# A change to a kernel

A Trainium2 kernel in raw Bass. Each change is traced through the code before it is run; then its result is given, and at the end why.

## The inputs

From the reference program:

~~~python
D_MODEL = 1024
BATCH = 1
SEQ = 512
DEPTH = 1
DEC_BATCH = 8
DEC_SEQ = 1
PAST_LEN = 2048
PAGE_SIZE = 128
NSA_HEADS = 8
NSA_KV_HEADS = 2
NSA_HD = 64
NSA_GROUP = NSA_HEADS // NSA_KV_HEADS
NSA_SCALE = NSA_HD ** -0.5
CMP_BLOCK = 32
CMP_STRIDE = 16
CMP_HID = 128
SEL_BLOCK = 64
SEL_TOP = 16
WINDOW = 512
SEL_Q_BLOCK = 64
WIN_Q_BLOCK = 128
FORCE_SCORE = 1e9
GDN_HEADS = 4
GDN_DK = 128
GDN_DV = 128
CONV_W = 4
GDN_CHUNK = 64
MEM_TOKENS = 256
MEM_HEADS = 4
MEM_HD = 128
MEM_SCALE = MEM_HD ** -0.5
D_FF = 4 * D_MODEL
ROPE_THETA = 10000.0
EPS = 1e-6
Q_NSA = NSA_HEADS * NSA_HD
KV_NSA = NSA_KV_HEADS * NSA_HD
GDN_QK = GDN_HEADS * GDN_DK
GDN_V = GDN_HEADS * GDN_DV
CONV_DIM = 2 * GDN_QK + GDN_V
MEM_Q = MEM_HEADS * MEM_HD
N_BRANCH = 3
IN_SPLITS = (Q_NSA, 6 * KV_NSA, 3 * NSA_HEADS, CONV_DIM, GDN_HEADS, GDN_HEADS, GDN_V, MEM_Q, N_BRANCH * D_MODEL)
IN_DIM = sum(IN_SPLITS)
kernel_name = 'hybrid_nsa_gdn_memory_decoder_step'
~~~

The reference program's inputs, by name, type and shape:

~~~text
x_prompt: float32 [1, 512, 1024]
x_sample: float32 [8, 1, 1024]
cache_cmp_kv: float32 [160, 128, 2, 2, 64]
cache_sel_kv: float32 [160, 128, 2, 2, 64]
cache_win_kv: float32 [8, 512, 2, 2, 64]
state_gdn: float32 [8, 4, 128, 128]
state_gdn_conv: float32 [8, 3, 1536]
cache_mem_kv: float32 [8, 256, 2, 4, 128]
page_table: int32 [8, 16]
mem_prompt: float32 [1, 256, 1024]
g_mix: float32 [1024]
w_in: float32 [1024, 6944]
nsa_q_norm: float32 [64]
nsa_k_norm: float32 [3, 64]
cmp_pe: float32 [2, 32, 64]
cmp_w1: float32 [2, 2048, 128]
cmp_w2: float32 [2, 128, 64]
gdn_conv_w: float32 [4, 1536]
gdn_A_log: float32 [4]
gdn_dt_bias: float32 [4]
gdn_o_norm: float32 [128]
g_mem: float32 [1024]
w_mem_kv: float32 [1024, 1024]
mem_q_norm: float32 [128]
mem_k_norm: float32 [128]
w_br_nsa: float32 [512, 1024]
w_br_gdn: float32 [512, 1024]
w_br_mem: float32 [512, 1024]
w_out: float32 [1024, 1024]
g_ffn: float32 [1024]
w_ff1: float32 [1024, 4096]
w_ff2: float32 [4096, 1024]
~~~

## The kernel

This version passes the check below. Parts that the changes do not touch are left out, as marked.

~~~python
from contextlib import ExitStack
import numpy as np
import concourse.bass as bass
from concourse import mybir
F32 = mybir.dt.float32
I32 = mybir.dt.int32
F32R = mybir.dt.float32r
ALU = mybir.AluOpType
ACT = mybir.ActivationFunctionType
AX = mybir.AxisListType.X
P = 128
DM = 1024
SEQ = 512
NB = 8
NT = SEQ + NB
TT = SEQ // P
HALF = NT // 2
WCOLS = 256
WM = WCOLS // P
# ... lines 20 to 23 left out
NH, NG, HD = 8, 2, 64
HPG = NH // NG
CB, CS = 32, 16
NCMP = PAST // CS - 1
PCMP = SEQ // CS - 1
NSEL = PAST // 64 + 1
WIN = 512
GH, GD = 4, 128
MT, MH, MD = 256, 4, 128
CONV = 3 * GH * GD
CC = CONV // P
# ... lines 35 to 81 left out
    at, off = {}, 0
    for k, v in parts.items():
        at[k] = (off, v.shape[1])
# ... lines 85 to 94 left out
class Count:
    def __init__(self, sem):
        self.sem, self.n = sem, 0
    def inc(self, ins, k=1):
        ins.then_inc(self.sem, k)
        self.n += k
        return self.n
class Chain(Count):
    def __init__(self, sem, eng):
        super().__init__(sem)
        self.eng = eng
    def step(self, ins):
        self.inc(ins)
        self.eng.wait_ge(self.sem, self.n)
class Steps:
    def __init__(self, sem, names):
        self.sem, self.names, self.n = sem, names, 0
    def done(self, ins, name, t):
        assert self.names[self.n % len(self.names)] == name and self.n // len(self.names) == t, (name, t, self.n)
        ins.then_inc(self.sem, 1)
        self.n += 1
    def wait(self, eng, name, t):
        if t >= 0:
            eng.wait_ge(self.sem, t * len(self.names) + self.names.index(name) + 1)
class Kernel:
# ... lines 120 to 124 left out
        n, at = -(-int(np.prod(shape[1:])) // 8) * 8, self.words // 8 * 8
# ... lines 126 to 132 left out
    def sb(self, name, shape):
        n, at = -(-int(np.prod(shape[1:])) // 8) * 8, 0
        for a, b in sorted(self.taken.values()):
            if at + n <= a:
                break
            at = max(at, b)
        assert at + n <= self.words and name not in self.taken, (name, at, n, self.taken)
        self.taken[name] = (at, at + n)
        return self.view(name, shape, F32)
    def view(self, name, shape, dtype):
        self.tensors += 1
        t = self.nc.alloc_sbuf_tensor_at(f"{name}_{self.tensors}", shape, dtype, offset=self.base + 4 * self.taken[name][0])
        return t[tuple(slice(0, n) for n in shape)]
# ... lines 146 to 152 left out
    def sem(self, name):
# ... lines 154 to 169 left out
    def C(self, name, a=None, b=None):
        off, n = self.const_at[name]
        a, b = a or 0, n if b is None else b
        return self.consts[:, off + a:off + b]
    def build(self):
        nc = self.nc
        with self.stack:
# ... lines 177 to 181 left out
            self.ps = self.stack.enter_context(nc.psum_tensor("ps", [P, 8, 512], F32))
            self.consts = self.sb("consts", [P, sum(n for _, n in self.const_at.values())])
            self.gcol = self.sb("gcol", [P, 104])
            self.w_loaded = [self.sem(f"w_loaded{i}") for i in range(2)]
            self.w_high, self.w_split = self.sem("w_high"), self.sem("w_split")
            self.x_split = Count(self.sem("x_split"))
            self.issued, self.splits, self.loaded_at = 0, 0, []
            self.acc = self.sem("acc")
# ... lines 190 to 193 left out
            self.vecs_loaded = self.sem("vecs_loaded")
# ... lines 195 to 207 left out
        n, at = self.issued, 0
# ... lines 209 to 225 left out
        cut = lambda x: x[n % 2][:, 0:chunks, 0:width]
# ... lines 227 to 233 left out
    def split_acts(self, dve, x, high, low):
        self.x_split.n += 1
        ins = self.high_low(dve, x, high, low, self.x_split.sem, self.x_split.n)
# ... lines 237 to 246 left out
    def stage_compress(self):
        nc, I, ps = self.nc, self.I, self.ps
# ... lines 249 to 252 left out
        self.vc = self.sb_high("vc", [P, NB, P])
        NCH, J, NP = PAGE // CS, CS // 2, NB * PAGES
# ... lines 255 to 268 left out
        x_tok = [self.view("vc", [P, DM], F32)] + [self.sb(f"x_tok{i}", [P, DM]) for i in range(1, XB)]
# ... lines 270 to 280 left out
        XT = [self.sb(f"XT{i}", [P, 2, J, NG, NP]) for i in range(4)]
        HK = [self.sb(f"HK{i}", [P, NG, NP]) for i in range(2)]
        HV = self.sb("HV", [P, NG, NB, NCH, PAGES])
        S = self.sem
# ... lines 285 to 294 left out
        with nc.Block() as block:
# ... lines 296 to 327 left out
            def _(pe):
# ... lines 329 to 332 left out
                pe.transpose(ps[:, 7, 0:104], vrow[:, :], self.C("ident")[0:104, 0:104]).then_inc(gains_turned, 1)
# ... lines 334 to 451 left out
            def _(dve):
# ... lines 453 to 457 left out
                dve.tensor_scalar(ptS[:, :], self.C("seqrow"), ptF[:, :], None, ALU.mult).then_inc(counted, 1)
                dve.wait_ge(gains_turned, 1)
                dve.tensor_scalar(self.sel_rows[:, :], ps[:, 7, 104:104 + NB], float(P // PAGES), self.C("piece"), ALU.mult, ALU.add).then_inc(sel_numbered, 1)
# ... lines 461 to 468 left out
                def norm_recip(c):
                    at, k = slice(groups[c][0], groups[c][-1] + 1), 1 if c == 0 else 2
                    dve.wait_ge(n_root, k)
                    dve.reciprocal(ss[:, at], ss[:, at]).then_inc(n_rstd, 1)
# ... lines 473 to 476 left out
                def norm_gain(i, h):
                    R, ((full, _, _), t, g) = x_of[i][1], norm_dst[i]
                    dve.wait_ge(n_turned, 2 * i + h + 1)
                    dve.tensor_tensor(full[:, 4 * h:4 * h + 4, t:t + R], ps[:, 7, :].rearrange("p (c t) -> p c t", c=4)[:, :, 0:R],
                                      self.gcol[:, g + 4 * h:g + 4 * h + 4].unsqueeze(2).broadcast_to([P, 4, R]), ALU.mult).then_inc(n_kept, 1)
# ... lines 482 to 508 left out
                for h in range(2):
                    dve.wait_ge(v_ready, h + 1)
                    dve.tensor_copy(self.vc[:, 4 * h:4 * h + 4, :].rearrange("p b n -> p (b n)"), ps[:, 6 + h, :]).then_inc(k_kept, 1)
                dve.wait_ge(k_kept, NCH + 2)
                dve.wait_ge(self.x_split.sem, self.x_split.n)
# ... lines 514 to 516 left out
    def norm_stage_setup(self, tag):
        n = dict(ss=self.sb("ss", [P, 8]), xn=[self.sb(f"xn{i}", [P, DM]) for i in range(2)],
                 junk=self.sb("nj", [P, DM]),
                 squares=self.sem("squares" + tag), mean=self.sem("mean" + tag), root=self.sem("root" + tag),
                 rstd=self.sem("rstd" + tag), scaled=self.sem("scaled" + tag), turned=self.sem("turned" + tag), kept=self.sem("kept" + tag))
# ... lines 522 to 535 left out
    def norm_dve(self, dve, srcs, parts):
        n, ps = self.n, self.ps
# ... lines 538 to 541 left out
        dve.reciprocal(n["ss"][:, :], n["ss"][:, :]).then_inc(n["rstd"], 1)
        dve.wait_ge(n["rstd"], 1)
        for i in range(len(srcs) + 1):
# ... lines 545 to 549 left out
            if i:
                _, R, dst, g = srcs[i - 1]
                for h in range(2):
                    dve.wait_ge(n["turned"], 2 * (i - 1) + h + 1)
                    b = (2 * (i - 1) + h) % 4
                    dve.tensor_tensor(dst[:, 4 * h:4 * h + 4, :], ps[:, b, :].rearrange("p (c t) -> p c t", c=4)[:, :, 0:R],
                                      self.gcol[:, g + 4 * h:g + 4 * h + 4].unsqueeze(2).broadcast_to([P, 4, R]), ALU.mult).then_inc(n["kept"], 1)
# ... lines 557 to 559 left out
        n, ps = self.n, self.ps
# ... lines 561 to 571 left out
        n, at = self.issued, 0
# ... lines 573 to 580 left out
    def stage_inputs(self):
        nc, I, O, ps, W = self.nc, self.I, self.O, self.ps, WCOLS
        w_in, ident = I["w_in"], self.C("ident")
        self.mem_kv = mem_kv = self.sb("mem_kv", [P, 2, 2 * MH * MD])
        self.proj = proj = self.sb("proj", [P, TT + 1, TOKCOLS])
# ... lines 586 to 621 left out
        at = [0.0]
# ... lines 623 to 637 left out
        self.qT, self.kT = (mh[:, 4 * NT * i:4 * NT * (i + 1)].rearrange("p (c t) -> p c t", t=NT) for i in range(2))
# ... lines 639 to 652 left out
        bufT, tmp, cs = self.sb("bufT", [P, CC, 3 * NB]), self.sb("ctmp", [P, 2, CC, NB]), self.sb("csum", [P, CC, NB])
        tmp2, nega = self.sb("gtmp", [P, 3, (TT + 1) * GH]), self.sb("nega", [P, GH])
        self.u_dram = [nc.dram_tensor("scratch_u" + x, (P, KC, NT), F32, kind="Internal").ap() for x in ("high", "low")]
        S = self.local_sem
# ... lines 657 to 703 left out
        with nc.Block() as block:
# ... lines 705 to 744 left out
            def heads_dve(dve, ch):
# ... lines 746 to 755 left out
                for g in groups:
                    D = HD if g in "qk" else MD
                    for t in range(row_tiles[g]):
# ... lines 759 to 761 left out
                        dve.tensor_reduce(sums(g, t), x.rearrange("p (h d) -> p h d", d=D), AX, ALU.add).then_inc(summed, 1)
# ... lines 763 to 770 left out
                    for t in range(row_tiles[g]):
# ... lines 772 to 781 left out
                        if g == "q":
# ... lines 783 to 785 left out
                            over = lambda a: a.unsqueeze(1).broadcast_to([R, NH, a.shape[1]])
                        else:
# ... lines 788 to 790 left out
                            over = lambda a: a.unsqueeze(1).unsqueeze(1).broadcast_to([R, 3, NG, a.shape[1]])
# ... lines 792 to 812 left out
            def conv_dve(dve, ch):
# ... lines 814 to 872 left out
                dve.tensor_tensor(graw[:, :, SEQ:NT], cs[:, :, :], tmp[:, 0], ALU.add).then_inc(convd, 1)
# ... lines 874 to 879 left out
            def _(sp):
# ... lines 881 to 895 left out
                for i, name in enumerate(("cmp", "sel", "win")):
                    c = C_KV + 256 * i
                    sp.dma_start(O["p_" + name][0].rearrange("(t p) v g d -> p t (v g d)", p=P), proj[:, 0:TT, c:c + 256]).then_inc(stored, 16)
                    sp.dma_start(O["s_" + name][:, WIN - 1 if name == "win" else 0].rearrange("b v g d -> b (v g d)"), proj[0:NB, TT, c:c + 256]).then_inc(stored, 16)
# ... lines 900 to 904 left out
            def _(pool):
                pool.memset(self.qblk[:, :, :], 0.0).then_inc(zeroed, 1)
                pool.memset(qbd[:, :, :], 0.0).then_inc(zeroed, 1)
                for k, u in enumerate(samples):
# ... lines 909 to 912 left out
                    pool.tensor_tensor(proj[0:NB, TT, a:a + n], parts[:, 0, 0:n], parts[:, 1, 0:n], ALU.add).then_inc(s_whole, 1)
            @block.tensor
            def _(pe):
# ... lines 916 to 921 left out
                def dense():
                    last = -1
                    for u, (n, kind, x, N, a) in enumerate(units):
# ... lines 925 to 944 left out
                        else:
                            X = M if kind == "mem" else U
# ... lines 947 to 994 left out
            def _(act):
                def dense():
                    for u in range(NU):
                        if by_act[u]:
# ... lines 999 to 1008 left out
                            act.copy(out_of(u), acc_of(u)).then_inc(kept[0], 1)
# ... lines 1010 to 1026 left out
                def sides():
# ... lines 1028 to 1033 left out
                    act.copy(proj[0:NB, TT, C_GN:C_GN + 32], o[0:NB, TT]).then_inc(side_kept, 1)
                    for g in groups:
                        for t in range(row_tiles[g]):
# ... lines 1037 to 1047 left out
                            act.copy(dst, o[:, :].rearrange("p (c t) -> p c t", c=4)[:, :, 0:R]).then_inc(side_kept, 1)
# ... lines 1049 to 1052 left out
                    act.copy(self.knT[:, :, :], o[:, NH * NB:(NH + 2) * NB].rearrange("p (h b) -> p h b", h=2)).then_inc(side_kept, 1)
                    act.wait_ge(chain, ready["k", TT])
                    act.dma_start(buf[:, :], I["state_gdn_conv"].rearrange("b j c -> (b j) c")).then_inc(buf_in, 16)
                    for i in range(3):
                        yield key_conv[0] + 4.6 + i
                        act.copy(bufT[:, 4 * i:4 * i + 4, :], take(("buf", i)).rearrange("p (c t) -> p c t", c=4)[:, :, 0:3 * NB]).then_inc(side_kept, 1)
                    for i in range(3):
# ... lines 1060 to 1063 left out
                        act.copy(newc[:, 512 * i:512 * i + 512], o[0:3 + NB, :]).then_inc(side_kept, 1)
                def conv():
# ... lines 1066 to 1070 left out
                    act.activation(tmp2[:, 1, :], tmp2[:, 1, :], ACT.Exp, scale=-1.0).then_inc(gact, 1)
                    act.activation(nega[:, :], self.V("gdn_A_log"), ACT.Exp).then_inc(gact, 1)
# ... lines 1073 to 1089 left out
    def delta_setup(self):
        S = self.local_sem
# ... lines 1092 to 1111 left out
    def delta_pe(self, pe, t):
        L, b, p, v, a, g2, key, ps, cT = self.LEVELS, self.d, self.d_pe, self.d_dve, self.d_act, self.d_pool, self.delta_key, self.ps, self.cT
        tok, ident, state = slice(t * P, (t + 1) * P), self.C("ident"), self.d["state"]
# ... lines 1115 to 1136 left out
        for name, n, after in (("qn", 1, "qn"), ("qe", 2, "qe"), ("kn", 0, "vb"), ("kb", 3, "kd")):
# ... lines 1138 to 1148 left out
        for l in range(1, L):
# ... lines 1150 to 1155 left out
            v.wait(pe, f"XT{l - 1}", t)
# ... lines 1157 to 1161 left out
        v.wait(pe, f"XT{L - 1}", t)
# ... lines 1163 to 1180 left out
    def delta_act(self, act, t):
        L, b, p, v, a, g2, key = self.LEVELS, self.d, self.d_pe, self.d_dve, self.d_act, self.d_pool, self.delta_key
        sc, so, sq = b["sc"], b["so"], b["sq"]
        bank = lambda n: self.ps[:, 4 + n, :].rearrange("p (h d) -> p h d", h=GH)
        yield key(t, 0)
        v.wait(act, "sc", t)
# ... lines 1187 to 1197 left out
        for name, n in (("qn", 1), ("qe", 2), ("kn", 0), ("kb", 3)):
            p.wait(act, "t" + name, t)
            a.done(act.copy(b[name + "T"][:, :, :], bank(n)), name + "T", t)
        for l in range(1, L):
# ... lines 1202 to 1205 left out
            a.done(act.copy(b["Y"][:, :, :], bank(3)), f"Y{l}", t)
# ... lines 1207 to 1211 left out
        a.done(act.copy(b["vn"][:, :, :], bank(3)), "vn", t)
# ... lines 1213 to 1217 left out
    def delta_dve(self, dve, ch, t):
        L, b, p, v, a, g2, key = self.LEVELS, self.d, self.d_pe, self.d_dve, self.d_act, self.d_pool, self.delta_key
        DEC, DL, LAST, ED, EDL, EL, RQ, RK, RQE, RKB, RKBE, RKD = range(12)
        sc, so, sq, state, beta, ident, ps = b["sc"], b["so"], b["sq"], b["state"], self.beta[:, t, :], self.C("ident"), self.ps
        bank = lambda n: ps[:, 4 + n, :].rearrange("p (h d) -> p h d", h=GH)
        bc = lambda x: x.unsqueeze(2).broadcast_to([P, GH, P])
        heads = lambda x: x.unsqueeze(1).broadcast_to([P, GH, P])
        X, XT, Am = b["X"], b["XT"], b["Am"]
        yield key(t, 0)
        p.wait(dve, "dec", t)
        ch.inc(dve.tensor_copy(sc[:, DEC, :], ps[:, 5, 0:GH]))
        ch.step(dve.tensor_copy(sc[:, LAST, :], ps[:, 5, GH:2 * GH]))
        v.done(dve.tensor_tensor(sc[:, DL, :], sc[:, LAST, :], sc[:, DEC, :], ALU.subtract), "sc", t)
        for h in range(GH):
            ins = dve.tensor_scalar(b["E"][:, h, :], ps[:, 4, h * P:(h + 1) * P], sc[:, DEC, h:h + 1], 0.0, ALU.subtract, ALU.min)
            if h < GH - 1:
                ch.inc(ins)
        dve.wait_ge(ch.sem, ch.n)
# ... lines 1236 to 1238 left out
        ch.step(dve.tensor_reduce(sc[:, RQ:RK + 1, :].rearrange("p a h -> p (a h)"), sq[:, :, :], AX, ALU.add))
        v.done(dve.tensor_scalar(sc[:, RQ:RK + 1, :], sc[:, RQ:RK + 1, :], EPS, None, ALU.add), "ss", t)
        a.wait(dve, "rt", t)
        ch.step(dve.reciprocal(sc[:, RQ:RK + 1, :], sc[:, RQ:RK + 1, :]))
        ch.inc(dve.tensor_tensor(sc[:, RKB, :], sc[:, RK, :], beta, ALU.mult))
        ch.step(dve.tensor_scalar(sc[:, RQ, :], sc[:, RQ, :], float(GD) ** -0.5, None, ALU.mult))
        ch.inc(dve.tensor_tensor(sc[:, RQE, :], sc[:, RQ, :], sc[:, ED, :], ALU.mult))
        ch.inc(dve.tensor_tensor(sc[:, RKBE, :], sc[:, RKB, :], sc[:, ED, :], ALU.mult))
        v.done(dve.tensor_tensor(sc[:, RKD, :], sc[:, RK, :], sc[:, EDL, :], ALU.mult), "rt", t)
        dve.wait_ge(ch.sem, ch.n)
        v.wait(dve, "rt", t)
        yield key(t, 2)
        for name, n, r in (("qn", 2, RQ), ("qe", 2, RQE), ("kn", 3, RK), ("kb", 3, RKB), ("vb", 0, None), ("kbe", 3, RKBE), ("kd", 3, RKD)):
            if name == "vb":
                p.wait(dve, "tv", t)
            v.done(dve.tensor_tensor(b[name][:, :, :], bank(n), bc(beta if r is None else sc[:, r, :]), ALU.mult), name, t)
# ... lines 1255 to 1262 left out
        v.done(dve.tensor_tensor(Am[0][:, :, :], b["AT"][:, :, :], heads(self.C("levels", 0, P)), ALU.mult), "Am0", t)
        v.wait(dve, "Am0", t)
        v.done(dve.tensor_tensor(XT[0][:, :, :], heads(ident), Am[0][:, :, :], ALU.subtract), "XT0", t)
        p.wait(dve, "Y0", t)
        v.done(dve.scalar_tensor_tensor(X[0][:, :, :], bank(3), -1.0, heads(ident), ALU.mult, ALU.add), "X0", t)
        v.wait(dve, "X0", t)
        for l in range(1, L):
            yield key(t, 4.5 + l)
            x, xt, y, yt = X[(l + 1) % 2], XT[(l + 1) % 2], X[l % 2], XT[l % 2]
# ... lines 1272 to 1275 left out
            v.done(dve.scalar_tensor_tensor(yt[:, :, :], bank(1), -1.0, xt[:, :, :], ALU.mult, ALU.add), f"XT{l}", t)
            v.wait(dve, f"XT{l}", t)
        yield key(t, 12)
        a.wait(dve, "sqo", t)
        ch.step(dve.tensor_reduce(so[:, :], sq[:, 0:GH, :], AX, ALU.add))
# ... lines 1281 to 1284 left out
        else:
            ch.step(dve.tensor_tensor(state[:, :, :], state[:, :, :], bc(sc[:, EL, :]), ALU.mult))
            v.done(dve.tensor_tensor(state[:, :, :], state[:, :, :], bank(1), ALU.add), "state", t)
        a.wait(dve, "ro", t)
        ch.step(dve.reciprocal(so[:, :], so[:, :]))
        v.done(dve.tensor_tensor(sq[:, 0:GH, :], bank(0), bc(so), ALU.mult), "out", t)
        v.wait(dve, "out", t)
    def delta_pool(self, pool, t):
        L, b, p, v, a, g2, key = self.LEVELS, self.d, self.d_pe, self.d_dve, self.d_act, self.d_pool, self.delta_key
        sq, proj = b["sq"], self.proj
        heads = lambda x: x.unsqueeze(1).broadcast_to([P, GH, P])
        yield key(t, 1)
        a.wait(pool, "E", t)
        g2.done(pool.tensor_tensor(b["E"][:, :, :], b["E"][:, :, :], heads(self.C("upper")), ALU.mult), "e2", t)
        for l in range(1, L):
# ... lines 1300 to 1308 left out
            g2.done(pool.tensor_tensor(b["Am"][l % 2][:, :, :], b["AT"][:, :, :], heads(self.C("levels", l * P, (l + 1) * P)), ALU.mult), f"Am{l}", t)
        yield key(t, 12)
        z = proj[:, t, tok_col(C_Z):tok_col(C_Z) + GH * GD].rearrange("p (h d) -> p h d", d=GD)
# ... lines 1312 to 1315 left out
    def stage_prompt_mixers(self):
        assert SEQ // 64 <= 16 and SEQ <= WIN
        nc, I, O, ps, proj = self.nc, self.I, self.O, self.ps, self.proj
        self.ring_filled = 1
        self.qmpad = self.sb_high("qmpad", [P, NB, MH, 32])
        self.compress_setup()
        self.ring = [self.view("w1", [P, PAGES * 256], F32)]
        self.filled = [self.sem(f"e_slot{k}") for k in range(7)]
        XT, HT = self.sb("XT", [P, 4, SEQ // 2]), self.sb("HT", [P, 2, 2, PCMP])
# ... lines 1325 to 1333 stand in the diff
        w_loaded = S("d_w")
        turned, kept, gelu, small_ready, small_kept = (S("d_" + x) for x in ("turned", "kept", "gelu", "small", "smallkept"))
        gates, zeroed, stored = S("d_gates"), S("d_zeroed"), S("d_stored")
        c_s, c_max, c_exp, c_p, c_t, c_tk, c_o, c_done, c_chain = (S("dc_" + x) for x in ("s", "max", "exp", "p", "t", "tk", "o", "done", "chain"))
        s_ready, nmax, p_ready, pt_ready, pt_kept, o_ready, o_done, v_chain = (S("u_" + x) for x in (
            "scores", "max", "exp", "turned", "kept", "out", "done", "chain"))
        hid0 = 2 * NB
        ident = self.C("ident")
        query = lambda qt: slice(qt * P, (qt + 1) * P)
        pairs = []
        for qt in range(TT):
            for i in range(NH // 2):
                for br in range(2):
                    pairs.append((br, qt, 2 * i))
                if i % 2 == 0:
                    pairs.append((2, qt, i))
        NU = len(pairs)
# ... lines 1351 to 1361 stand in the diff
                return [self.mem_kv[:, c, MH * MD + (h + a) * MD:MH * MD + (h + a + 1) * MD] for c in range(MT // P)]
            vcol = C_KV + 256 * (br + 1) + P + h // HPG * HD
            return [proj[:, c, vcol:vcol + HD] for c in range(qt + 1)]
        with nc.Block() as block:
            def cmp_pe(pe):
                yield 0
                for q in range(2):
                    for c in range(4):
# ... lines 1370 to 1376 stand in the diff
                    for m in range(CB // 2):
# ... lines 1378 to 1384 stand in the diff
                        pe.matmul(ps[half * HD:half * HD + HD, 0, g * 32:g * 32 + PCMP], self.w2[:, 0, :], HT[:, 0, g, :], start=True, stop=True)
# ... lines 1386 to 1414 stand in the diff
                    if u:
                        pe.wait_ge(p_ready, 2 * u)
                    for a in range(2):
                        if br == 2:
                            q, k = self.qmT[:, h + a, query(qt)], self.kmT[:, h + a, :]
                        else:
                            lo = a * HD
                            q, k = self.qT[lo:lo + HD, h // 2, query(qt)], self.kT[lo:lo + HD, br * NG + h // HPG, 0:(qt + 1) * P]
                        ins = pe.matmul(ps[:, a, 0:tiles_of(u) * P], q, k, start=True, stop=True)
                    ins.then_inc(s_ready, 1)
                def turn(u, r):
# ... lines 1426 to 1429 left out
                    for a in (range(2) if rounds_of(u) == 1 else (r,)):
                        for c in range(n):
                            at = (a * n if rounds_of(u) == 1 else 0) + c
                            ins = pe.transpose(ps[:, 2, at * P:(at + 1) * P], Pb[u % 2][:, a, c * P:(c + 1) * P], ident)
# ... lines 1434 to 1444 left out
                pe.wait_ge(c_done, TT)
# ... lines 1446 to 1457 left out
                        turn(u - 1, 1)
            @block.tensor
            def _(pe):
                by_key(cmp_pe(pe), pair_pe(pe), *(self.delta_pe(pe, t) for t in range(TT)))
            def cmp_act(act):
                yield 0
                for t in range(TT + 1):
# ... lines 1465 to 1485 stand in the diff
                    act.wait_ge(nmax, u + 1)
                    if u >= 2:
                        act.wait_ge(pt_ready, round0[u - 1])
                    if u >= 4:
                        act.wait_ge(o_done, u - 3)
                    for a in range(2):
                        act.activation(Pb[u % 2][:, a, 0:n], ps[:, a, 0:n], ACT.Exp, bias=nm[:, u % 2, a:a + 1],
                                       accum_out=rs[:, u % 4, a:a + 1]).then_inc(p_ready, 1)
                def keep(u, r):
# ... lines 1495 to 1499 left out
                    act.copy(PTb[u % 2][:, r * n:r * n + w], ps[:, 2, 0:w]).then_inc(pt_kept, 1)
# ... lines 1501 to 1513 left out
            def cmp_dve(dve, ch):
                yield 4
                for q in range(2):
                    dve.wait_ge(turned, q + 1)
                    for g in range(NG):
                        bank = ps[g * HD:(g + 1) * HD, q, :].rearrange("p (c v t e) -> p c v t e", c=2, v=2, e=2)
                        for e in range(2):
# ... lines 1521 to 1551 stand in the diff
                    s = ps[:, 0:2, 0:n]
                    dve.wait_ge(s_ready, u + 1)
                    if pairs[u][0] < 2:
                        ch.step(dve.tensor_tensor(s[:, :, n - P:n], s[:, :, n - P:n], self.C("causal").unsqueeze(1).broadcast_to([P, 2, P]), ALU.add))
                    dve.tensor_reduce(nm[:, u % 2, :], s, AX, ALU.max, negate=True).then_inc(nmax, 1)
                def finish(u):
                    br, qt, h = pairs[u]
                    dve.wait_ge(o_ready, u + 1)
                    ch.step(dve.reciprocal(rg[:, :], rs[:, u % 4, :]))
                    if br == 2:
                        c = tok_col(C_QM) + h * MD
                        dve.tensor_tensor(proj[:, qt, c:c + 2 * MD].rearrange("p (a d) -> p a d", a=2), ps[:, 3, 0:2 * MD].rearrange("p (a d) -> p a d", a=2),
                                          rg.unsqueeze(2).broadcast_to([P, 2, MD]), ALU.mult).then_inc(o_done, 1)
                        return
                    ch.step(dve.tensor_tensor(rg[:, :], rg[:, :], self.gate[:, qt, 3 * h + 1 + br:3 * h + 5 + br:3], ALU.mult))
                    for a in range(2):
                        dst = proj[:, qt, (h + a) * HD:(h + a + 1) * HD]
                        ins = dve.scalar_tensor_tensor(dst, ps[:, 3, a * HD:(a + 1) * HD], rg[:, a:a + 1], dst, ALU.mult, ALU.add)
                        if a == 0:
                            ch.inc(ins)
                    dve.wait_ge(ch.sem, ch.n)
                    ins.then_inc(o_done, 1)
                yield beat(0, 0)
                dve.wait_ge(c_done, TT)
# ... lines 1576 to 1582 left out
                        dve.wait_ge(o_done, u - 1)
            @block.vector
            def _(dve):
                c_ch, u_ch, g_ch = Chain(c_chain, dve), Chain(v_chain, dve), Chain(self.d_chain, dve)
                dve.tensor_copy(self.cTs[:, :, :], self.cT[:, :, SEQ:NT])
                by_key(cmp_dve(dve, c_ch), pair_dve(dve, u_ch), *(self.delta_dve(dve, g_ch, t) for t in range(TT)))
            def gather_pool(pool):
                yield 0
# ... lines 1591 to 1597 stand in the diff
            def _(pool):
                by_key(gather_pool(pool), *(self.delta_pool(pool, t) for t in range(TT)))
            @block.sync
            def _(sp):
                for v in range(2):
                    for h in range(2):
                        sp.dma_start(self.w1[:, v, 8 * h:8 * h + 8, :], I["cmp_w1"].rearrange("v (m p) f -> v p m f", p=P)[v, :, 8 * h:8 * h + 8]).then_inc(w_loaded, 16)
# ... lines 1605 to 1608 left out
        self.free("w2", "hbias", "XT", "HT", "kcp", "vcp", "sc", "cs", "Pb0", "Pb1", "PTb0", "nm", "rs", "rg",
# ... lines 1610 to 1614 left out
    def stage_sample_attention(self):
        nc, I, O, ps, proj = self.nc, self.I, self.O, self.ps, self.proj
        ident = self.C("ident")
# ... lines 1618 to 1623 left out
        PT = proj[:, 0:TT, C_KV:C_KV + 4 * P].rearrange("p a (b n) -> p a b n", n=P)
        PTn, newp = self.sb("PTn", [NB, P]), self.sb("newp", [P, NB])
        assert self.taken["kcT"][0] == self.taken["vc"][1]
        Ss = self.view("vc", [P, PAST + 1], F32)
        pc, PTc = [PT[:, 0, r, 0:NCMP] for r in range(R4)], [PT[:, 0, 2 + r, :] for r in range(R4)]
# ... lines 1629 to 1634 left out
        obr = ring[4][0:NB, 0:3 * NH * HD].rearrange("b (i c) -> b i c", i=3)
# ... lines 1636 to 1662 left out
        S = self.local_sem
        gathered, fetched = self.filled, [S(f"e_fetched{k}") for k in range(RING)]
        c_s, c_max, c_exp, c_pt, c_ptk, c_imp, c_impk, c_o, c_chain, c_done = ([S(f"e{r}_" + x) for r in range(R4)] for x in (
# ... lines 1666 to 1670 left out
        self.mem_back = self.sem("e_memback")
# ... lines 1672 to 1709 left out
        with nc.Block() as block:
            def cmp_pe(pe, r):
# ... lines 1712 to 1716 left out
                ins.then_inc(c_s[r], 1)
                yield key(-1, 1)
                pe.wait_ge(c_chain[r], 2)
                pe.transpose(bank(1)[0:NCMP, 0:P], pc[r], ident).then_inc(c_pt[r], 1)
                yield key(-1, 2)
                pe.wait_ge(c_ptk[r], 1)
                pe.matmul(bank(2)[:, 0:NSEL], PTc[r][0:NCMP, :], self.C("cmp2sel")[0:NCMP, :], start=True, stop=True).then_inc(c_imp[r], 1)
                for j in range(4):
                    ins = pe.matmul(rows32(3, j)[:, 0:P], PTc[r][0:NCMP, 32 * j:32 * j + 32], self.vc[0:NCMP, 4 * r + j, :], start=True, stop=True)
                ins.then_inc(c_o[r], 1)
                yield key(-1, 3)
                pe.wait_ge(c_impk[r], 1)
                pe.matmul(bank(0)[:, 0:NSEL], self.C("group"), imp[r][:, 0, :], start=True, stop=True).then_inc(c_imp[r], 1)
# ... lines 1730 to 1775 left out
            def probs_pe(pe, n):
# ... lines 1777 to 1802 left out
                if br != "mem":
                    yield prob_key(n, NPROB(br))
                    pe.wait_ge(masked, 2 * r + (br == "win") + 1)
                    pe.transpose(bank(pe, u)[0:NB, 0:P], newp[:, :], ident).then_inc(turned, 1)
# ... lines 1807 to 1816 left out
            def _(pe):
                by_key(*(cmp_pe(pe, r) for r in range(R4)))
                for r in range(R4):
                    pe.wait_ge(c_done[r], 1)
# ... lines 1821 to 1835 left out
            def _(sp):
# ... lines 1837 to 1848 left out
                for i, br in enumerate(("cmp", "sel", "win")):
                    for g in range(NG):
                        sp.dma_start(obr[:, i, g * HPG * HD:(g + 1) * HPG * HD].rearrange("b (h d) -> b h d", d=HD),
                                     scr[br][:, g * HPG:(g + 1) * HPG, g * HD:(g + 1) * HD]).then_inc(back, 16)
                sp.wait_ge(o_scr[(NJ - 1) % 2], 16 * (NJ // 2))
                for h in range(MH):
                    c = tok_col(C_QM) + h * MD
                    sp.dma_start(proj[0:NB, TT, c:c + MD], scr["mem"][:, h, h * MD:(h + 1) * MD]).then_inc(self.mem_back, 16)
            def keys_keep(eng, copy, n, mine):
                br, r = jobs[n]
                u = key_units[n]
                for i in range(GROUPS[br]):
                    for j in range(4):
                        yield turn_key(n, i, j)
                        if own(u) == mine:
# ... lines 1864 to 1867 left out
                            if br == "mem":
                                copy(KM[:, j, :, i * P:(i + 1) * P], src.rearrange("p (h t) -> p h t", h=MH)).then_inc(kept[mine], 1)
                            else:
                                copy(KT[:, i % 2, j, :], src).then_inc(kept[mine], 1)
                        u += 1
            def probs_keep(eng, copy, n, mine):
# ... lines 1874 to 1876 left out
                for i in range(NPROB(br) + (br != "mem")):
                    yield prob_key(n, i)
                    if own(u) == mine:
# ... lines 1880 to 1882 left out
                        if i < NPROB(br):
                            copy(PT[:, i, 0:w, :], ps[:, 5 + u % 2, 0:w * P].rearrange("p (t q) -> p t q", t=w)).then_inc(kept[mine], 1)
                        else:
                            copy(PTn[:, :], ps[0:NB, 5 + u % 2, 0:P]).then_inc(kept[mine], 1)
# ... lines 1887 to 1892 left out
            def cmp_act(act, r):
                yield key(-1, 0)
                act.wait_ge(c_max[r], 1)
                act.activation(pc[r], ps[:, 4 * r, 0:NCMP], ACT.Exp, bias=cst[r][:, 0:1], accum_out=cst[r][:, 1:2]).then_inc(c_exp[r], 1)
                yield key(-1, 1)
                act.wait_ge(c_pt[r], 1)
                act.copy(PTc[r][0:NCMP, :], ps[0:NCMP, 4 * r + 1, 0:P]).then_inc(c_ptk[r], 1)
# ... lines 1900 to 1902 left out
            def soft_act(act, n):
                br, r = jobs[n]
                for i in range(NPROB(br)):
# ... lines 1906 to 1909 left out
                    act.activation(Ss[:, a:b], Ss[:, a:b], ACT.Exp, bias=st[:, 0:1], accum_out=sm[:, i:i + 1]).then_inc(p_ready, 1)
# ... lines 1911 to 1919 left out
            def cmp_dve(dve, ch, r):
                s, m = cst[r], imp[r]
                yield key(-1, 0)
                dve.wait_ge(c_s[r], 1)
                dve.tensor_reduce(s[:, 0:1], ps[:, 4 * r, 0:NCMP], AX, ALU.max, negate=True).then_inc(c_max[r], 1)
                yield key(-1, 1)
                dve.wait_ge(c_exp[r], 1)
                dve.reciprocal(s[:, 2:3], s[:, 1:2]).then_inc(c_chain[r], 1)
# ... lines 1928 to 1932 left out
                dve.wait_ge(c_o[r], 1)
# ... lines 1934 to 1937 left out
                dve.sem_inc(c_done[r], 1)
# ... lines 1939 to 1945 left out
            def soft_dve(dve, ch, n):
                br, r = jobs[n]
                T, NP = TILES[br], NPROB(br)
# ... lines 1949 to 1966 left out
                dve.tensor_reduce(st[:, 0:1], Ss[:, 0:L + (br != "mem")], AX, ALU.max, negate=True).then_inc(nmax, 1)
                yield key(n + 1, 5.9)
                dve.wait_ge(p_ready, prob0[n + 1])
                if br != "mem":
                    if n:
                        dve.wait_ge(turned, prob_units[n - 1] + NPROB(jobs[n - 1][0]) + (jobs[n - 1][0] != "mem"))
                    dve.tensor_scalar(newp[:, :], self.C("seqmask", NB * r, NB * r + NB), Ss[:, L:L + 1], None, ALU.mult).then_inc(masked, 1)
# ... lines 1974 to 2012 left out
    def stage_tail(self):
        nc, I, O, ps, proj, W = self.nc, self.I, self.O, self.ps, self.proj, WCOLS
        ident, cTs, acc, u0 = self.C("ident"), self.cTs, self.acc, self.units
# ... lines 2016 to 2025 left out
        at, _ = self.taken["proj"]
# ... lines 2027 to 2030 left out
        at, spare = self.const_at["levels"][0], sum(self.const_at["sin"])
# ... lines 2032 to 2046 left out
        BP = Q // 3
# ... lines 2048 to 2072 left out
        S = self.local_sem
# ... lines 2074 to 2082 left out
        with nc.Block() as block:
# ... lines 2084 to 2192 left out
            def _(act):
# ... lines 2194 to 2203 left out
                def turn():
                    for i, (br, t) in enumerate(turns):
# ... lines 2206 to 2208 left out
                        act.copy(oH[:, br, :, t * P:t * P + rows(t)], src).then_inc(oH_kept, 1)
# ... lines 2210 to 2226 left out
            def _(dve):
# ... lines 2228 to 2241 left out
                def dense():
                    for n, (kind, q) in enumerate(seq):
                        if kind == "gate":
                            continue
                        for i, (m, tok) in enumerate(U):
                            yield unit_at(n, i + 1) + 0.1
                            u = NU * q + i
                            dst, high, lo = (x[:, WM * (q % BP) + m, tok] for x in (self.mergedT, self.mergedH, self.mergedL))
# ... lines 2250 to 2266 left out
                def turn():
                    for i, (br, t) in enumerate(turns):
# ... lines 2269 to 2272 left out
                        dve.tensor_tensor(cut(oL), src, cut(oH).bitcast(F32), ALU.subtract).then_inc(oL_kept, 1)
                def sample():
# ... lines 2275 to 2282 left out
                    each = lambda x: x.unsqueeze(2).broadcast_to([NB, GH, NB])
# ... lines 2284 to 2338 left out
                dve.wait_ge(self.x_split.sem, self.x_split.n)
# ... lines 2340 to 2348 left out
    def stage_out_ffn(self):
        nc, I, O, ps = self.nc, self.I, self.O, self.ps
        S = self.local_sem
# ... lines 2352 to 2379 left out
        X = (self.mergedH, self.mergedL)
        first, f0 = base + NO, self.units
        U = [(m, slice(HALF * e, HALF * e + HALF)) for e in range(2) for m in range(WM)]
        QUARTERS, HT = DFF // DM, DM // WCOLS
# ... lines 2384 to 2391 left out
        with nc.Block() as block:
# ... lines 2393 to 2419 left out
            def _(pe):
# ... lines 2421 to 2461 left out
                def quarter(q, start, finish=False):
                    for j in range(QT):
                        pe.wait_ge(self.w_split, q * QT + (first + j + 1))
                        for i in range(NU):
                            if start and j == 0 and i % WM == 0:
                                pe.wait_ge(self.x_split.sem, x0 + 2 * (3 if i == 0 else UN))
# ... lines 2468 to 2516 left out
            def _(dve):
# ... lines 2518 to 2527 left out
                def norm_keep(k):
# ... lines 2529 to 2531 left out
                    for e in range(2):
                        dve.wait_ge(n_turned, 2 * k + e + 1)
                        dve.tensor_tensor(full[:, 4 * e:4 * e + 4], ps[:, 2 + e, :].rearrange("p (c t) -> p c t", c=4)[:, :, 0:R],
                                          self.gcol[:, 16 + 4 * e:20 + 4 * e].unsqueeze(2).broadcast_to([P, 4, R]), ALU.mult).then_inc(n_kept, 1)
# ... lines 2536 to 2551 left out
                for k, t in enumerate(order):
# ... lines 2553 to 2561 left out
                    dve.reciprocal(ss[0:R, t, 2:3], ss[0:R, t, 2:3]).then_inc(rstd, 1)
# ... lines 2563 to 2621 left out
    arrays, ins = {}, {}
    table, at = shape_constants()
# ... lines 2624 to 2626 left out
        ins[name] = nc.dram_tensor("in_" + name, a.shape, mybir.dt.from_np(a.dtype), kind="ExternalInput").ap()
# ... lines 2628 to 2633 left out
~~~

## The check

Each version is built for the chip and then run in the instruction-level simulator with its race detector on. The run must end, and the outputs must be finite and agree with the reference within bounds. A version can fail by a data race, a semaphore race, a deadlock, NaN or inf, wrong values, a read of memory that it has not written, or a refusal by the build. The simulator fills memory that was never written with NaN and refuses most reads of bytes that still belong to an earlier tile.

## Change 1, to the kernel above

~~~diff
--- before.py
+++ after.py
@@ -1325,9 +1325,9 @@
         kc = self.sb("kcp", [P, NG, 32])
         vc = self.sb("vcp", [32, P])
         self.gate = self.sb_high("gate", [P, TT + 1, 3 * NH])
-        sc, cs = self.sb("sc", [P, NH, 32]), self.sb("cs", [P, 2, NH])
+        sc, cs = self.sb("sc", [P, 2, TT, HPG, 32]), self.sb("cs", [P, 2, 2 * TT * HPG])
         Pb, PTb = [self.sb(f"Pb{i}", [P, 2, SEQ]) for i in range(2)], [self.sb("PTb0", [P, 2 * SEQ]), self.view("XT", [P, 2 * SEQ], F32)]
-        PTc = self.view("PTb0", [32, NH, P], F32)
+        PTc = [self.view(x, [32, NH, P], F32) for x in ("PTb0", "XT")]
         nm, rs, rg = self.sb("nm", [P, 2, 2]), self.sb("rs", [P, 4, 2]), self.sb("rg", [P, 2])
         self.delta_setup()
         S = self.local_sem
@@ -1351,11 +1351,11 @@
         tiles_of = lambda u: MT // P if pairs[u][0] == 2 else pairs[u][1] + 1
         rounds_of = lambda u: 1 if tiles_of(u) <= 2 else 2
         round0 = [sum(rounds_of(w) for w in range(u)) for u in range(NU + 1)]
-        beats = [76.0]
+        beats = [52.0]
         for u in range(NU + 2):
             beats.append(beats[-1] + (2.6 + 0.65 * tiles_of(min(u, NU - 1))) * 1.02)
         beat = lambda u, x: beats[u] + x * (beats[u + 1] - beats[u])
-        cmp_key = lambda qt, k: 40 + 9 * qt + k
+        cmp_key = lambda qt, k: 36 + 3.2 * qt + k
         def values_of(u, a):
             br, qt, h = pairs[u]
             if br == 2:
@@ -1370,7 +1370,7 @@
                         a = C_KV + c % 2 * P
                         ins = pe.transpose(ps[:, q, c * P:(c + 1) * P], proj[:, 2 * q + c // 2, a:a + P], ident)
                     ins.then_inc(turned, 1)
-                yield 24
+                yield 13.0
                 pe.wait_ge(w_loaded, 80)
                 pe.wait_ge(kept, 4)
                 for v in range(2):
@@ -1378,7 +1378,7 @@
                         ins = pe.matmul(ps[:, 2 + v, 0:2 * PCMP], self.w1[:, v, m, :], XT[:, 2 * v:2 * v + 2, m:m + 8 * (PCMP - 1) + 1:8],
                                         start=(m == 0), stop=(m == CB // 2 - 1))
                     ins.then_inc(self.hid_ready, 1)
-                yield 36
+                yield 20.0
                 pe.wait_ge(gelu, 2)
                 for g in range(NG):
                     for half in range(2):
@@ -1386,29 +1386,34 @@
                 for g in range(NG):
                     ins = pe.matmul(ps[0:PCMP, 1, g * HD:(g + 1) * HD], HT[:, 1, g, :], self.w2[:, 1, :], start=True, stop=True)
                 ins.then_inc(small_ready, 1)
+                yield 23.0
+                pe.wait_ge(small_kept, 2)
                 for qt in range(TT):
+                    for h in range(NH):
+                        lo, at = h % 2 * HD, (qt * HPG + h // 2) * 32
+                        ins = pe.matmul(ps[:, h % 2, at:at + 32], self.qT[lo:lo + HD, h // 2, query(qt)],
+                                        kc[lo:lo + HD, h // HPG, :], start=True, stop=True)
+                ins.then_inc(c_s, 1)
+                for qt in range(TT + 1):
                     yield cmp_key(qt, 0)
                     if qt == 0:
-                        pe.wait_ge(small_kept, 2)
-                    else:
-                        pe.wait_ge(c_done, qt)
-                    for h in range(NH):
-                        lo = h % 2 * HD
-                        ins = pe.matmul(ps[:, h % 2, h // 2 * 32:(h // 2 + 1) * 32], self.qT[lo:lo + HD, h // 2, query(qt)],
-                                        kc[lo:lo + HD, h // HPG, :], start=True, stop=True)
-                    ins.then_inc(c_s, 1)
-                    yield cmp_key(qt, 5)
-                    pe.wait_ge(c_p, qt + 1)
-                    for h in range(NH):
-                        ins = pe.transpose(ps[0:32, 2 + h // HPG, h % HPG * P:(h % HPG + 1) * P], sc[:, h % 2 * HPG + h // 2, :], ident)
-                        if h % HPG == HPG - 1:
-                            ins.then_inc(c_t, 1)
-                    yield cmp_key(qt, 7)
-                    pe.wait_ge(c_tk, 2 * qt + 2)
-                    for h in range(NH):
-                        g = h // HPG
-                        ins = pe.matmul(ps[:, 0, h * HD:(h + 1) * HD], PTc[:, h, :], vc[:, g * HD:(g + 1) * HD], start=True, stop=True)
-                    ins.then_inc(c_o, 1)
+                        pe.wait_ge(c_p, 1)
+                    if qt < TT:
+                        for h in range(NH):
+                            if h % HPG == 0 and qt:
+                                pe.wait_ge(c_tk, 2 * qt - 1 + h // HPG)
+                            ins = pe.transpose(ps[0:32, 2 + h // HPG, h % HPG * P:(h % HPG + 1) * P], sc[:, h % 2, qt, h // 2, :], ident)
+                            if h % HPG == HPG - 1:
+                                ins.then_inc(c_t, 1)
+                    yield cmp_key(qt, 1.0)
+                    if qt:
+                        pe.wait_ge(c_tk, 2 * qt)
+                        if qt > 2:
+                            pe.wait_ge(c_done, qt - 2)
+                        for h in range(NH):
+                            g = h // HPG
+                            ins = pe.matmul(ps[:, (qt - 1) % 2, h * HD:(h + 1) * HD], PTc[(qt - 1) % 2][:, h, :], vc[:, g * HD:(g + 1) * HD], start=True, stop=True)
+                        ins.then_inc(c_o, 1)
             def pair_pe(pe):
                 def scores(u):
                     br, qt, h = pairs[u]
@@ -1465,21 +1470,21 @@
                     act.activation(self.gate[0:rows(t), t, :], proj[0:rows(t), t, C_GN:C_GN + 24], ACT.Sigmoid).then_inc(gates, 1)
                 act.wait_ge(zeroed, 3)
                 act.copy(self.qmpad.rearrange("p b h c -> p b (h c)")[:, :, 0:P:33], self.qmT[:, :, SEQ:NT].rearrange("p h b -> p b h"))
-                yield 34
+                yield 19.0
                 for v in range(2):
                     act.wait_ge(self.hid_ready, hid0 + v + 1)
                     act.activation(HT[:, v, :, :], ps[:, 2 + v, 0:2 * PCMP].rearrange("p (g n) -> p g n", g=2),
                                    ACT.Gelu_apprx_tanh, bias=self.hbias[:, v:v + 1]).then_inc(gelu, 1)
+                yield 28.0
+                act.wait_ge(c_max, 1)
+                act.activation(sc[:, :, :, :, :], sc[:, :, :, :, :], ACT.Exp).then_inc(c_exp, 1)
                 for qt in range(TT):
-                    yield cmp_key(qt, 2)
-                    act.wait_ge(c_max, qt + 1)
-                    act.activation(sc[:, :, :], sc[:, :, :], ACT.Exp).then_inc(c_exp, 1)
-                    yield cmp_key(qt, 6)
+                    yield cmp_key(qt, 0.6)
                     for i in range(2):
                         act.wait_ge(c_t, 2 * qt + i + 1)
-                        if qt:
-                            act.wait_ge(c_o, qt)
-                        act.copy(PTc[:, HPG * i:HPG * i + HPG, :], ps[0:32, 2 + i, :].rearrange("p (h t) -> p h t", h=HPG)).then_inc(c_tk, 1)
+                        if qt >= 2:
+                            act.wait_ge(c_o, qt - 1)
+                        act.copy(PTc[qt % 2][:, HPG * i:HPG * i + HPG, :], ps[0:32, 2 + i, :].rearrange("p (h t) -> p h t", h=HPG)).then_inc(c_tk, 1)
             def pair_act(act):
                 def exp(u):
                     n = tiles_of(u) * P
@@ -1521,31 +1526,37 @@
                             dst = XT.rearrange("p (v g) t -> p v g t", v=2)[e * HD:(e + 1) * HD, :, g, q * P:(q + 1) * P]
                             ins = dve.tensor_copy(dst.rearrange("p v (c t) -> p c v t", c=2), bank[:, :, :, :, e])
                         ins.then_inc(kept, 1)
-                yield 37
+                yield 21.0
                 dve.wait_ge(small_ready, 1)
                 dve.wait_ge(zeroed, 2)
                 dve.tensor_copy(kc[:, :, 0:PCMP], ps[:, 0, 0:64].rearrange("p (g n) -> p g n", g=2)[:, :, 0:PCMP]).then_inc(small_kept, 1)
                 dve.tensor_copy(vc[0:PCMP, :], ps[0:PCMP, 1, 0:P]).then_inc(small_kept, 1)
                 dve.wait_ge(gates, TT + 1)
-                over = lambda a: a.unsqueeze(1).broadcast_to([P, NH, 32])
-                each = lambda a: a.unsqueeze(2).broadcast_to([P, NH, 32])
+                each = lambda a: a.unsqueeze(2).broadcast_to([P, 2 * TT * HPG, 32])
+                over = lambda name: self.C(name).rearrange("p (t n) -> p t n", n=32).unsqueeze(2).broadcast_to([P, TT, HPG, 32])
+                flat = sc.rearrange("p e t h n -> p (e t h) n")
+                yield 24.0
+                dve.wait_ge(c_s, 1)
+                for e in range(2):
+                    ins = dve.tensor_tensor(sc[:, e], ps[:, e, :].rearrange("p (t h n) -> p t h n", t=TT, h=HPG), over("cmpbias"), ALU.add)
+                    ch.inc(ins)
+                dve.wait_ge(ch.sem, ch.n)
+                ch.step(dve.tensor_reduce(cs[:, 0, :], flat, AX, ALU.max))
+                dve.tensor_tensor(flat, flat, each(cs[:, 0, :]), ALU.subtract).then_inc(c_max, 1)
+                yield 30.0
+                dve.wait_ge(c_exp, 1)
+                ch.step(dve.tensor_reduce(cs[:, 1, :], flat, AX, ALU.add))
+                ch.step(dve.reciprocal(cs[:, 1, :], cs[:, 1, :]))
+                ch.step(dve.tensor_tensor(flat, flat, each(cs[:, 1, :]), ALU.mult))
+                ch.inc(dve.tensor_tensor(sc[:, 0], sc[:, 0], over("cmpok"), ALU.mult))
+                ins = dve.tensor_tensor(sc[:, 1], sc[:, 1], over("cmpok"), ALU.mult)
+                dve.wait_ge(ch.sem, ch.n)
+                ins.then_inc(c_p, 1)
                 for qt in range(TT):
-                    yield cmp_key(qt, 1)
-                    dve.wait_ge(c_s, qt + 1)
-                    ch.step(dve.tensor_tensor(sc.rearrange("p (e h) n -> p e h n", e=2), ps[:, 0:2, 0:HPG * 32].rearrange("p e (h n) -> p e h n", h=HPG),
-                                              self.C("cmpbias", 32 * qt, 32 * qt + 32).unsqueeze(1).unsqueeze(1).broadcast_to([P, 2, HPG, 32]), ALU.add))
-                    ch.step(dve.tensor_reduce(cs[:, 0, :], sc[:, :, :], AX, ALU.max))
-                    dve.tensor_tensor(sc[:, :, :], sc[:, :, :], each(cs[:, 0, :]), ALU.subtract).then_inc(c_max, 1)
-                    yield cmp_key(qt, 3)
-                    dve.wait_ge(c_exp, qt + 1)
-                    ch.step(dve.tensor_reduce(cs[:, 1, :], sc[:, :, :], AX, ALU.add))
-                    ch.step(dve.reciprocal(cs[:, 1, :], cs[:, 1, :]))
-                    ch.step(dve.tensor_tensor(sc[:, :, :], sc[:, :, :], each(cs[:, 1, :]), ALU.mult))
-                    dve.tensor_tensor(sc[:, :, :], sc[:, :, :], over(self.C("cmpok", 32 * qt, 32 * qt + 32)), ALU.mult).then_inc(c_p, 1)
-                    yield cmp_key(qt, 8)
+                    yield cmp_key(qt, 5.2)
                     dve.wait_ge(c_o, qt + 1)
                     g0 = self.gate[:, qt, 0:3 * NH:3].unsqueeze(2).broadcast_to([P, NH, HD])
-                    dve.tensor_tensor(proj[:, qt, 0:NH * HD].rearrange("p (h d) -> p h d", d=HD), ps[:, 0, :].rearrange("p (h d) -> p h d", d=HD), g0, ALU.mult).then_inc(c_done, 1)
+                    dve.tensor_tensor(proj[:, qt, 0:NH * HD].rearrange("p (h d) -> p h d", d=HD), ps[:, qt % 2, :].rearrange("p (h d) -> p h d", d=HD), g0, ALU.mult).then_inc(c_done, 1)
             def pair_dve(dve, ch):
                 def biggest(u):
                     n = tiles_of(u) * P
@@ -1591,7 +1602,7 @@
                 pool.memset(kc[:, :, :], 0.0).then_inc(zeroed, 1)
                 pool.memset(vc[:, :], 0.0).then_inc(zeroed, 1)
                 pool.memset(self.qmpad[:, :, :, :], 0.0).then_inc(zeroed, 1)
-                yield 42
+                yield 20.0
                 pool.wait_ge(self.hid_ready, hid0 + 2)
                 self.gather_piece(pool, 0, 0)
             @block.gpsimd
~~~

### Trace

1. The diff, hunk by hunk.
 - `sc` becomes [P,2,TT,HPG,32], `cs` becomes [P,2,32], and `PTc` becomes two views, over `PTb0` and `XT`.
 - `beats` starts at 52. `cmp_key` is 36 + 3.2·qt + k.
 - PE keys for the hidden layer and the small matmuls become 13 and 20.
 - PE computes all scores at key 23 into banks 0/1, with one `c_s`. Transposes go to banks 2/3 and outputs to bank (qt-1)%2, one trip late.
 - Act: gelu at 19, one Exp at 28, copies into `PTc[qt % 2]`.
 - DVE: softmax over everything at 24 and 30, then gating from bank qt%2.
 - Pool: the gather moves from key 42 to 20.

2. Score shapes. `at = (qt * HPG + h // 2) * 32`: qt=0,h=0 gives 0; qt=2,h=5 gives 320; qt=3,h=7 gives 480, ending at 512. Each bank is filled exactly, 2 KiB. Every matmul is a lone start/stop group on its own columns, so clearing the written bits of the bank (the Trainium skill's PSUM page) loses no sum. Could different row tiles meet in one bank? `lo` is h%2·64 and the bank is h%2, so each row tile keeps its own bank.

3. Who used banks 0/1 before? They held the kc and vc results, which DVE copies out with `small_kept` 1 and 2. PE waits `small_kept` 2. DVE's copies stand behind `zeroed` 2, so the zero column of `kc` written by Pool is also ordered before PE reads it.

4. DVE softmax. It waits `c_s` 1 (all 32 matmuls). Two adds write sc[:,0] and sc[:,1], both counted on `ch`, then `wait_ge(ch.sem, ch.n)`. Operand shapes: [P,4,4,32] from the bank, and `over("cmpbias")` broadcast to the same. The old slices 32·qt to 32·qt+32 show four blocks of 32; an exact width of 128 is set in omitted lines. The reduce of `flat` [P,32,32] gives `cs[:,0,:]` [P,32] and is stepped. The subtract increments `c_max`. Act waits 1, runs Exp in place, and gives `c_exp` 1; DVE waits 1. Sum, reciprocal and multiply are each stepped before the next reader.

5. Is `c_p` sound? The e=0 multiply increments `ch`; the e=1 multiply carries `c_p`, and the wait between is issued after the e=1 multiply. The two touch disjoint halves. PE reads both halves after `c_p`. The Trainium skill's TensorE page calls the VectorE queue strict FIFO, and the printed `finish` and `kept` lines signal on the last of two DVE instructions for both. The e=1 completion therefore stands for the e=0 one.

6. Index order. PE transposes `sc[:, h % 2, qt, h // 2, :]`; the scores of head h were placed at bank h%2, slot (qt, h//2), and the add keeps (t h n). These match. Bias and ok rows vary with t only. The value matmul takes `vc` columns of g = h//4, and `PTc` slot h comes from bank 2+h//4, column h%4. These match too.

7. Transpose banks. qt=0 writes banks 2 and 3 after `c_p` 1; the gelu reads of those banks precede `gelu` 2, which PE waited on. For qt=1, h=0 waits `c_tk` 1 (copy of bank 2), and h=4 waits 2 (bank 3). For qt=3 they are 5 and 6. Each is exactly the copy of the same bank one trip earlier.

8. Output banks. PE trip 1 writes bank 0 after `c_tk` 2; trip 2 writes bank 1 after 4; trip 3 writes bank 0 after 6 and `c_done` 1; trip 4 writes bank 1 after 8 and `c_done` 2. DVE trip 0 read bank 0 and gave `c_done` 1; trip 1 read bank 1 and gave 2. The score banks were read by DVE before `c_p`. Both reuses are covered.

9. `PTc` slots. Act qt=0 and qt=1 write slots 0 and 1 with no `c_o` wait. qt=2 waits `c_o` 1 (slot 0 read), and qt=3 waits `c_o` 2 (slot 1 read). Is slot 1, which is `XT`, still being read at qt=1? The readers of `XT` are the hidden matmuls. Act waited for `hid_ready` hid0+2 at key 19, after the last of them, and DVE's writes precede those through `kept` 4. Slot size is 8·128 = 1024 words, and XT is 4·256 = 1024. The pair phase later writes `PTb` only after PE's `c_done` TT, which follows `c_o` 4, so the slot 1 reads are over.

10. Could the new keys close a cycle? Producer to consumer: kept 4 → PE 13 → act 19 → PE 20 → DVE 21 → PE 23 → DVE 24 → act 28 → DVE 30 → PE 36 → act 36.6 → PE 39.2/40.2 → DVE 41.2. Trip 2: PE 42.4 needs act 39.8; act 43.0 needs PE 42.4 and `c_o` 1 at 40.2; PE 43.4 needs act 39.8. Trip 3: PE 46.6 needs act 43.0 and DVE 41.2. Last: PE 49.8 needs act 46.2 and DVE 44.4; DVE 50.8 needs 49.8. Pairs start at 52, above 50.8. Each of the waits listed here has a strictly lower producer key, so interleaving with the delta generators, whose keys are unchanged, likely adds no cycle. Delta uses banks 4 to 7.

11. Gather at key 20: it writes the `w1` view after `hid_ready` hid0+2, produced at PE 13, so the readers of w1 are finished. Pool's `zeroed` memsets stay before it.

12. Operand legality. The Exp operand has four free dimensions, but it is one contiguous 1024-word run. DVE operands keep three free dimensions at most. Whether an uncollapsed form would be refused rests on the builder; nothing printed shows a refusal.

13. Space: `sc` grows by 768 words and `cs` by 48, 3264 bytes together. The total cannot be formed from the printed lines. The names stay the same in the free list.

14. Weighing. No unordered access, miscount or cycle was found. The riskiest new access is act's write of `PTc[1]` over `XT`, closed by `act.wait_ge(self.hid_ready, hid0 + v + 1)`; next is bank 0 at trip 3, closed by `pe.wait_ge(c_done, qt - 2)`. Remaining doubts are the SBUF room and the five-dimensional view. The forecast is that the version passes.

Verdict before the run: it passes the check (chance of passing: 83 in 100).

### Result

The version passed the check. It also gave the right result on a Trainium2 chip.

## Why change 1 passed

A near version deadlocked:

~~~text
DeadlockException: Deadlock detected!
simulate(): machine quiescent with 55 timeline(s) still parked — deadlock:
  core 0 I-5044: parked on SemWait { wait: SyncWait { sync_type: semaphore, id: 156, ant_name: Some("dc_done"), wait_mode: sem_ge_imm, wait_value: Some(4), wait_reg: None }, receive_overhead_ns: 29 }
  core 0 I-6348: parked on SemWait { wait: SyncWait { sync_type: semaphore, id: 114, ant_name: Some("gp_pe"), wait_mode: sem_ge_imm, wait_value: Some(29), wait_reg: None }, receive_overhead_ns: 8 }
[cut]
~~~

From that version to this one:

~~~diff
--- before.py
+++ after.py
@@ -1352,5 +1352,5 @@
         rounds_of = lambda u: 1 if tiles_of(u) <= 2 else 2
         round0 = [sum(rounds_of(w) for w in range(u)) for u in range(NU + 1)]
-        beats = [50.0]
+        beats = [52.0]
         for u in range(NU + 2):
             beats.append(beats[-1] + (2.6 + 0.65 * tiles_of(min(u, NU - 1))) * 1.02)
~~~

The tightest place is where the pair phase joins the compressed branch on one queue. The last gating multiply sits at `yield cmp_key(qt, 5.2)`, which for qt=3 is 36 + 9.6 + 5.2 = 50.8, and it raises `c_done` to 4. `pair_dve` begins with `yield beat(0, 0)` and then `dve.wait_ge(c_done, TT)`, so it needs that same 4. Both generators feed the vector engine through `by_key`, which evidently issues them in key order. An engine that waits there holds everything behind it.

With `beats = [52.0]` the multiply is issued before the wait. With `beats = [50.0]` the wait comes first, at 50 against 50.8, and blocks the only instruction that could satisfy it. The message agrees: I-5044 is parked on `dc_done` for value 4. It does not name the engine; it is likely the PE, though the vector engine also waits for `c_done` TT. I-6348, parked on `gp_pe` for 29, is likely delta work caught behind it.

The rule comes from the code, and the only line that differs confirms it. The score banks, the output banks and the two `PTc` slots are guarded between them by `small_kept`, `c_s`, `c_p`, `c_tk`, `c_o`, `c_done` and `hid_ready`.

The trace in hindsight. The forecast was right. Step 10 decided it: it computed the last gating key as 50.8 and compared it with the start at 52, the margin the near version lacked. Step 14 ranked the `PTc[1]` write over `XT` and bank 0 as riskiest instead of this margin. The claim in step 10 that the delta generators add no cycle rested on left-out lines, since their key function is not printed. The mask width of 128 in step 4 also rested on left-out lines. The result settles both for this version, along with the SBUF room of step 13 and the four free dimensions of the Exp operand in step 12.

To carry over. When keys that merge several instruction streams onto one in-order engine are retimed, check that the increment that brings a semaphore to the awaited count is issued before the wait for that count on that same engine; here 50.8 had to stay below the first beat.
